# A change to a kernel

A Trainium2 kernel in Tile. Each change is traced through the code before it is run; then its result is given, and at the end why.

## The inputs

From the reference program:

~~~python
D_MODEL = 1024
BATCH = 1
SEQ = 512
DEPTH = 1
N_META = 16
BLOCK = 128
PAD_FRONT = BLOCK - N_META
N_HEADS = 8
QK_NOPE = 64
QK_ROPE = 32
V_DIM = 64
Q_LORA = 256
KV_LORA = 128
ROPE_THETA = 10000.0
ATTN_SCALE = (QK_NOPE + QK_ROPE) ** -0.5
ATTN_WIDTH = N_HEADS * V_DIM
CONV_DIM = 512
CONV_GROUPS = 8
CONV_W = 3
MIX_WIDTH = ATTN_WIDTH + CONV_DIM
IN_COLS = Q_LORA + KV_LORA + QK_ROPE + 3 * CONV_DIM
SPLITS = [Q_LORA, Q_LORA + KV_LORA, Q_LORA + KV_LORA + QK_ROPE,
          Q_LORA + KV_LORA + QK_ROPE + CONV_DIM, Q_LORA + KV_LORA + QK_ROPE + 2 * CONV_DIM]
N_GROUPS = 4
EXPERTS_PER_GROUP = 8
N_EXPERTS = N_GROUPS * EXPERTS_PER_GROUP
TOP_K = 2
D_FF = 256
EPS = 1e-6
NEG_INF = -1e30
kernel_name = "hymba_mla_shortconv_hier_moe"
_drawn_inputs = setup_inputs
def setup_inputs(seed: int = 0) -> dict:
    key = jax.random.key(seed)
    ks = jax.random.split(key, 32)
    f32 = jnp.float32
    def nrm(k, shape, fan_in):
        return jax.random.normal(k, shape, f32) * (fan_in ** -0.5)
    def gain(k, shape):
        return 1.0 + 0.05 * jax.random.normal(k, shape, f32)
    L = DEPTH
    return {
        "x": jax.random.normal(ks[0], (BATCH, SEQ, D_MODEL), f32),
        "positions": jnp.broadcast_to(jnp.arange(SEQ, dtype=jnp.int32), (BATCH, SEQ)),
        "meta_tokens": jax.random.normal(ks[1], (N_META, D_MODEL), f32),
        "pre_mix_norm": gain(ks[2], (L, D_MODEL)),
        "w_in": nrm(ks[3], (L, D_MODEL, IN_COLS), D_MODEL),
        "q_norm": gain(ks[4], (L, Q_LORA)),
        "w_uq": nrm(ks[5], (L, Q_LORA, N_HEADS * (QK_NOPE + QK_ROPE)), Q_LORA),
        "kv_norm": gain(ks[6], (L, KV_LORA)),
        "w_ukv": nrm(ks[7], (L, KV_LORA, N_HEADS * (QK_NOPE + V_DIM)), KV_LORA),
        "conv_w": nrm(ks[8], (L, CONV_W, CONV_DIM), CONV_W),
        "attn_out_norm": gain(ks[9], (L, ATTN_WIDTH)),
        "conv_out_norm": gain(ks[10], (L, CONV_DIM)),
        "w_out": nrm(ks[11], (L, MIX_WIDTH, D_MODEL), MIX_WIDTH),
        "post_mix_norm": gain(ks[12], (L, D_MODEL)),
        "pre_ffn_norm": gain(ks[13], (L, D_MODEL)),
        "w_group_router": nrm(ks[14], (L, D_MODEL, N_GROUPS), D_MODEL),
        "b_group_router": 0.01 * jax.random.normal(ks[15], (L, N_GROUPS), f32),
        "w_expert_router": nrm(ks[16], (L, D_MODEL, N_EXPERTS), D_MODEL),
        "b_expert_router": 0.01 * jax.random.normal(ks[17], (L, N_EXPERTS), f32),
        "w_gate": nrm(ks[18], (L, N_EXPERTS, D_MODEL, D_FF), D_MODEL),
        "w_up": nrm(ks[19], (L, N_EXPERTS, D_MODEL, D_FF), D_MODEL),
        "w_down": nrm(ks[20], (L, N_EXPERTS, D_FF, D_MODEL), D_FF),
        "w_sh_gate": nrm(ks[21], (L, D_MODEL, D_FF), D_MODEL),
        "w_sh_up": nrm(ks[22], (L, D_MODEL, D_FF), D_MODEL),
        "w_sh_down": nrm(ks[23], (L, D_FF, D_MODEL), D_FF),
        "post_ffn_norm": gain(ks[24], (L, D_MODEL)),
    }
def setup_inputs(seed=0):
    import zlib
    import numpy as np
    out = dict(_drawn_inputs(seed))
    spreads = {}
    factors = {'b_group_router': 82.935, 'b_expert_router': 3.627}
    for name, (base, spread) in spreads.items():
        noise = np.random.default_rng([zlib.crc32(name.encode()), seed]).standard_normal(out[name].shape)
        drawn = base * np.exp(spread * noise) if base else spread * noise
        out[name] = __import__('jax').numpy.asarray(drawn.astype(out[name].dtype))
    for name, factor in factors.items():
        out[name] = (out[name] * factor).astype(out[name].dtype)
    return out
~~~

## The kernel

This version passes the check below. Parts that the changes do not touch are left out, as marked.

~~~python
from contextlib import ExitStack
import concourse.bass as bass
import concourse.tile as tile
from concourse import mybir
from concourse.bass import ds
from concourse._compat import with_exitstack
F32 = mybir.dt.float32
F32R = mybir.dt.float32r
BF = mybir.dt.bfloat16
I32 = mybir.dt.int32
AF = mybir.ActivationFunctionType
OP = mybir.AluOpType
AX = mybir.AxisListType
ENG = mybir.EngineType
IOA = bass.IndirectOffsetOnAxis
P = 128
D = 1024
NT = 4
H = 8
SEQ = 512
NMETA = 16
EPS = 1e-6
SCALE = float((64 + 32) ** -0.5)
NE = 32
NP = NE // 2
CAP = 64
BIG = 65536
NEG = -1.0e30
NSLOT = 24
SW = 2056
OVF_AT = 5
HLPAIRS = ((0, 0), (0, 1), (1, 0))
INF = float("inf")
LOG = 0
NBANK = 8
TRACE = None
WARM = 20
AHEAD = 2
OUT_M = 8
K_WO = 1
CONV_FIRST = 12
GLAT = 9.0
OUT_EARLY = 1
LOOK = 3
PIECES = ((0, 512), (512, 768), (768, 1024))
P_ROUTER = 0
P_ROUTE = 1
G_POOL = 3
LAT = 0.13
LAT_FROM_PE = 0.28
LAT_TO_PE = 0.2
GROUPS = ((0, 3), (3, 4))
POOL_M = 4
class Progress:
    def __init__(self):
        self.t = dict.fromkeys(("PE", "DVE", "ACT", "POOL", "SP", "DMA"), 0.0)
        self.seen = {}
    @staticmethod
    def span(ap):
        if ap.space == bass.MemoryType.DRAM:
            return ap.name, 0, 1, 0, 1
        t = ap.tensor
        shape = list(t.shape)
        row = 1
        for q in shape[1:]:
            row *= q
        size = mybir.dt.size(ap.dtype)
        dims = list(ap.ap)
        p0, lo = divmod(int(ap.offset), row)
        hi = lo + 1 + sum(abs(s) * (n - 1) for s, n in dims[1:])
        return ap.name, lo * size, hi * size, p0, p0 + dims[0][1]
    def when(self, ap, write=False, eng="PE"):
        name, lo, hi, p0, p1 = self.span(ap)
        t = 0.0
        for a, b, q0, q1, end, w, e in self.seen.get(name, ()):
            if (w or write) and a < hi and lo < b and q0 < p1 and p0 < q1:
                if e != eng:
                    end += LAT_FROM_PE if e == "PE" else LAT_TO_PE if eng == "PE" else LAT
                elif e != "PE" and not write:
                    end += LAT
                t = max(t, end)
        return t
    def mark(self, ap, end, write, eng=None):
        name, lo, hi, p0, p1 = self.span(ap)
        old = self.seen.get(name, [])
        if write:
            old = [r for r in old if not (lo <= r[0] and r[1] <= hi and p0 <= r[2] and r[3] <= p1)]
        self.seen[name] = old[-60:] + [(lo, hi, p0, p1, end, write, eng)]
    def last(self, tile):
        return max([r[4] for r in self.seen.get(tile.name, ())], default=0.0)
    def cost(self, eng, op, outs, ins):
        n = max(q.free_size() for q in outs + ins)
        psum = any(q.space == bass.MemoryType.PSUM for q in outs + ins)
        if eng == "ACT":
            return 0.06 + n / 1200
        if eng == "POOL":
            return 0.13 + n * (0.0008 if op in ("memset", "iota") else 0.0023 if n > 16 else 0.18)
        if op == "reciprocal":
            return 0.06 + n * 0.006
        fast = op in ("tensor_copy", "tensor_scalar", "memset") and not psum
        return 0.065 + n / (1920 if fast else 960)
    def note(self, eng, op, a, k, cost=None):
        def ap(q):
            return hasattr(q, "tensor") and hasattr(q, "ap")
        k = dict(k)
        outs = [q for q in (k.pop("accum_out", None), k.pop("out", None)) if q is not None]
        a = list(a)
        if not any(True for q in outs if q is not None) or (a and ap(a[0]) and "out" not in k and len(outs) < 2 and op
                                                           not in ("indirect_dma_start",)):
            if a and ap(a[0]):
                outs.append(a.pop(0))
        ins = [q for q in list(a) + list(k.values()) if ap(q)]
# ... lines 113 to 117 left out
        by = "DMA" if "dma" in op else eng
# ... lines 119 to 134 left out
    def __init__(self, real, name, progress):
        self.real, self.name, self.progress = real, name, progress
    def __getattr__(self, op):
        f = getattr(self.real, op)
        def call(*a, **k):
            r = f(*a, **k)
            self.progress.note(self.name, op, a, k)
            return r
        return call
@with_exitstack
def hymba_kernel(ctx: ExitStack, tc: tile.TileContext, xT, xmT, x, meta, cpk, pos, wqkv, wconv, wuq, wukv,
                 wout, we, g_mix, g_ffn, g_post, wr, br, out):
    nc = tc.nc
    cp = ctx.enter_context(tc.tile_pool(name="cp", bufs=1))
    wk = ctx.enter_context(tc.tile_pool(name="wk", bufs=2))
    sl = ctx.enter_context(tc.tile_pool(name="sl", bufs=NSLOT))
    pp = ctx.enter_context(tc.tile_pool(name="pp", bufs=NBANK, space=bass.MemoryType.PSUM))
    dr = ctx.enter_context(tc.tile_pool(name="dr", bufs=1, space=bass.MemoryType.DRAM))
    ctx.enter_context(tc.manual_schedule())
    PR = Progress()
    V, S, G, Y = (Engine(e, n, PR) for e, n in ((nc.vector, "DVE"), (nc.scalar, "ACT"), (nc.gpsimd, "POOL"),
                                                (nc.sync, "SP")))
    T = nc.tensor
    class Slots:
        avail = [0.0] * NSLOT
        keep = NSLOT
        queue = []
        have = {}
    def log(what):
        if LOG:
            print(f"{PR.t['PE']:7.1f} {len(Slots.avail):3d} {Slots.keep:3d} {what} {len(Slots.have)}")
    def slot(name, dt=F32):
        assert Slots.avail, (name, list(Slots.have))
        t = sl.tile([P, SW], dt, name=name, tag="w")
        PR.mark(t, Slots.avail.pop(0), True)
        log("+ " + name)
        return t
    def pump():
        while Slots.queue and len(Slots.avail) > (Slots.keep if Slots.queue[0][3] is None else 1):
            if Slots.queue[0][3] and not Slots.queue[0][3]():
                break
            name, src, n, _ = Slots.queue.pop(0)
            t = slot(f"ld {name}")
            Y.dma_start(t[:, :n] if len(src.shape) == 2 else t[:, :n].rearrange("p (q d) -> p q d", q=2), src)
            Slots.have[name] = t
    def rel(*tiles):
        Slots.avail += [PR.last(t) for t in tiles]
        log(f"- {len(tiles)}")
        pump()
    def keep(n):
        Slots.keep = n
        pump()
    def got(name):
        if name not in Slots.have:
            raise RuntimeError(f"{name} is not loaded: free {len(Slots.avail)}, keep {Slots.keep}")
        return Slots.have.pop(name)
    banks = []
    held = []
    def done(t):
        if t in held:
            return INF
        r = PR.seen.get(t.name, ())
        w = max([q[4] for q in r if q[5]], default=0.0)
        e = max([q[4] for q in r if not q[5]], default=-1.0)
        return e if e >= w else INF
    def bank(name):
        t = pp.tile([P, 512], F32, name=name, tag="ps")
        if len(banks) >= NBANK:
            old = min(banks, key=done)
            assert done(old) < INF, (name, [b.name for b in banks])
            PR.mark(t, done(old), True)
            banks.remove(old)
        banks.append(t)
        return t
    def small(shape, name, dt=F32, bufs=1):
        return wk.tile(shape, dt, name=name, bufs=bufs)
    work = []
    def spawn(gen, prio):
        work.append([prio, len(work), None, gen])
        work.sort(key=lambda w: w[0])
    def run(until=None):
        while work and not (until and until()):
            now = PR.t["PE"]
            best, soon = None, INF
            pump()
            for w in work:
# ... lines 221 to 225 left out
            if best is None:
                raise RuntimeError(f"no work can go on: {[(w[0], w[3].__name__) for w in work]} {cv} {rt} "
                                   f"{len(Slots.avail)} {Slots.keep} {list(Slots.have)} {Slots.queue[:2]}")
            PR.t["PE"] = max(now, soon)
            try:
# ... lines 231 to 233 left out
    def at(*aps):
        return lambda: max(PR.when(a) for a in aps)
    def free_bank(n=1):
        def f():
            if len(banks) + n <= NBANK:
                return 0.0
            return sorted(done(b) for b in banks)[len(banks) + n - NBANK - 1]
        return f
    def room(n):
        return lambda: 0.0 if len(Slots.avail) >= n else INF
    def loaded(*names):
        return lambda: 0.0 if all(n in Slots.have for n in names) else INF
    def flag(d, *names):
        return lambda: 0.0 if all(n in d for n in names) else INF
    def idle(*eng):
        return lambda: max(PR.t[e] for e in eng) - 0.5
    def every(*needs):
        return lambda: max(f() for f in needs)
    def pe(f, cost, o, *ins, **kw):
        f(o, *ins, **kw)
        PR.note("PE", "mm", (o,) + ins, {}, cost)
    def mm(o, l, r, **kw):
        n = r.free_size()
        cost = max(4 * n / 2400, 0.19) if r.dtype == F32 else max(n / 2400, 0.107 if r.dtype == F32R else 0.055)
        pe(T.matmul, cost, o, l, r, **kw)
    def mm3(o, l, r, start=True, stop=True):
        for n, (a, b) in enumerate(HLPAIRS):
            mm(o, l[a], r[b], start=(start and n == 0), stop=(stop and n == 2))
    def cols(o, l, r, n, **kw):
        pe(T.matmul, max(4 * r.free_size() / 2400, 0.19) / n, o, l, r, **kw)
    def tr(o, i, idn=None):
        pe(T.transpose, 0.107, o, i, ident if idn is None else idn)
    def copy(o, i):
        n = o.free_size()
        if max(PR.t["ACT"], PR.t["PE"]) + 0.06 + n / 1200 <= max(PR.t["DVE"], PR.t["PE"]) + 0.065 + n / 960:
            S.activation(o, i, AF.Copy)
        else:
            V.tensor_copy(o, i)
    cv = {"m": 0}
    rt = {}
    t_d = dr.tile([SEQ, D], F32, name="t_d")
    h_d = dr.tile([SEQ, D], F32, name="h_d")
    XW = 514
    ck = cp.tile([P, cpk.shape[1]], F32, name="ck")
    G_PRE, G_Q, G_KV, G_AO, G_CO, C_W = 0, 8, 10, 11, 15, 19
    posi = cp.tile([P, NT], I32, name="posi")
    mt = slot("mt")
    xmr, xmg = (mt[:, D + i * P:D + (i + 1) * P].rearrange("p (k m) -> p k m", k=8) for i in range(2))
    m1 = slot("m1")
    vm, SMs = m1[:, 0:512], m1[:, 512:1024].rearrange("p (c h m) -> p c h m", c=NT, h=8)
    kmT = m1[:, 1024:1280].rearrange("p (h m) -> p h m", h=8)
    junk = m1.bitcast(BF)[:, 2 * 1280:2 * 1280 + D]
    xr = [slot(f"xr{i}") for i in range(2)]
    wq = [slot(f"wq{i}") for i in range(2)]
    for a, b in ((0, 1), (1, 2), (2, 4), (4, 6), (6, 8)):
        i, o = a // 4, a // 4 * 4
        Y.dma_start(wq[i][:, (a - o) * 416:(b - o) * 416], wqkv[:, a * 416:b * 416])
        if a == 0:
            S.dma_start(ck, cpk)
        Y.dma_start(xr[i][:, (a - o) * XW:(b - o) * XW], xT[:, a * XW:b * XW])
        if a == 2:
            Y.dma_start(xmr, xmT.rearrange("p (k m) -> p k m", k=8))
    xs = [slot(f"xs{i}") for i in range(2)]
    xh, xl = [slot(f"xh{i}", F32R) for i in range(2)], [slot(f"xl{i}", F32R) for i in range(2)]
    wqh, wql = [slot(f"wqh{i}", F32R) for i in range(2)], [slot(f"wql{i}", F32R) for i in range(2)]
    for q in range(2):
        Y.dma_start(xs[0][:, q * D:(q + 1) * D], x[q * P:(q + 1) * P, :])
    def queue_load(name, src, n=2048, ok=None):
        Slots.queue.append((name, src, n, ok))
    queue_load("conv0", wconv[0], ok=lambda: True)
    pump()
    Y.dma_start(mt[:NMETA, :D], meta)
    Y.dma_start(posi, pos)
    for q in range(2):
        Y.dma_start(xs[1][:, q * D:(q + 1) * D], x[(2 + q) * P:(3 + q) * P, :])
    queue_load("ukv", wukv, 1024, ok=lambda: True)
    queue_load("uq", wuq, ok=lambda: True)
    pump()
    for i in range(1, 6):
        queue_load(f"conv{i}", wconv[i], ok=lambda i=i: cv["m"] >= 2 * i - 4 and "go" in cv)
    for i in (2, 3, 0, 1):
        queue_load(f"out{i}", wout[:, i * 2048:(i + 1) * 2048],
                   ok=lambda i=i: cv["m"] >= OUT_M and ("att" in cv or i >= 2 and OUT_EARLY))
    pairs = [(j, j + NP) for j in range(NP)]
    for g in [(NE,)] + pairs:
        for i in range(3):
            if g == pairs[-1] and i == 2:
                queue_load("gp", g_post[None, :].to_broadcast([P, D]), D)
                for q in range(2):
                    queue_load(f"hb{q}", h_d[q * 256:(q + 1) * 256, :].rearrange("(q p) d -> p q d", p=P))
                for a, b in PIECES:
                    for e in g:
                        queue_load((e, 2, a), we[e, 2].rearrange("p (h f n) -> p h f n", h=2, f=2)[
                            :, a // 512, :, a % 512:a % 512 + b - a], 2 * (b - a))
                continue
            for e in g:
                queue_load((e, i), we[e, i])
    jp = small([P, P], "jp", I32)
    G.iota(jp, pattern=[[1, P]], base=0, channel_multiplier=-1)
    onesb = cp.tile([P, P], BF, name="onesb")
    V.memset(onesb, 1.0)
    ident = cp.tile([P, P], F32, name="ident")
    V.tensor_scalar(ident, jp, 0.0, None, op0=OP.is_equal)
    identb = cp.tile([P, P], BF, name="identb")
    V.tensor_copy(identb, ident)
    maskb = cp.tile([P, P], BF, name="maskb")
    V.tensor_scalar(maskb, jp, 0.0, NEG, op0=OP.is_gt, op1=OP.mult)
    upb = cp.tile([P, P], BF, name="upb")
    V.tensor_scalar(upb, jp, 0.0, None, op0=OP.is_gt)
    ones = cp.tile([P, 1], F32, name="ones")
    G.memset(ones, 1.0)
    neghalf = cp.tile([P, 16], F32, name="neghalf")
    G.memset(neghalf, -0.5)
    iot = cp.tile([P, SEQ], F32, name="iot")
    G.iota(iot, pattern=[[1, SEQ]], base=0, channel_multiplier=0, allow_small_or_imprecise_dtypes=True)
    iop = iot[:, 0:P]
    invf = cp.tile([P, 16], F32, name="invf")
    for i in range(16):
        G.memset(invf[:, i:i + 1], float(1.0 / (10000.0 ** (2 * i / 32.0))))
    G.memset(m1[:, 1024:1280], 0.0)
    sgn = cp.tile([P, NE], F32, name="sgn")
    G.memset(sgn[:, :NP], -1.0)
    G.memset(sgn[:, NP:], 1.0)
    desc = cp.tile([P, NE], F32, name="desc")
    G.iota(desc, pattern=[[-1, NE]], base=NE, channel_multiplier=0, allow_small_or_imprecise_dtypes=True)
    val = cp.tile([P, 2, NT, 2], F32, name="val")
    G.iota(val[:, :, :, 0], pattern=[[0, 2], [P, NT]], base=-BIG, channel_multiplier=1,
           allow_small_or_imprecise_dtypes=True)
    def rstd(o, ssq, invd):
        n = ssq.free_size()
        v = small([P, 16], "rst", bufs=4)
        V.tensor_scalar(v[:, :n], ssq, invd, EPS, op0=OP.mult, op1=OP.add)
        G.tensor_tensor(o, v[:, :n], neghalf[:, :n], op=OP.pow)
    def split_half(raw, q, name, g=None, lo=None):
        t = slot(name, F32R)
        src, hi = raw[:, q * 1024:(q + 1) * 1024], t.bitcast(F32)[:, :1024]
        if g is None:
            S.activation(t[:, :1024], src, AF.Copy)
            lo = lo or (V if PR.t["DVE"] + 1.2 < PR.t["POOL"] + 2.4 else G)
            lo.tensor_tensor(t[:, 1024:2048], src, hi, op=OP.subtract)
        else:
            S.activation(t[:, :1024], src, AF.Copy, scale=g)
            V.scalar_tensor_tensor(t[:, 1024:2048], src, g, hi, op0=OP.mult, op1=OP.subtract)
        return t
    kvs = slot("kvs", F32R)
    xmhl = kvs[:, 1280:1536].rearrange("p (a k m) -> p a k m", a=2, k=8)
    def xk(k, hl):
        return (xh, xl)[hl][k // 4][:, (k % 4) * XW:(k % 4 + 1) * XW]
    def wqk(k, hl):
        return (wqh, wql)[hl][k // 4][:, (k % 4) * 416:(k % 4 + 1) * 416]
# ... lines 384 to 387 left out
    for k in range(8):
        i, o = k // 4, (k % 4) * XW
        g = ck[:, G_PRE + k:G_PRE + k + 1]
        if k < 2 or k % 2 == 0:
            w0, w1 = (k % 4) * 416, (k % 4 + (1 if k < 2 else 2)) * 416
            S.activation(wqh[i][:, w0:w1], wq[i][:, w0:w1], AF.Copy)
# ... lines 394 to 397 left out
        for t in range(NT):
            mm3(pq[t][:, :416], [xk(k, a)[:, 2 + t * P:2 + (t + 1) * P] for a in range(2)],
                [wqk(k, a) for a in range(2)], k == 0, k == 7)
    V.tensor_tensor(xmg, xmr, ck[:, G_PRE:G_PRE + 8][:, :, None].to_broadcast([P, 8, NMETA]), op=OP.mult)
    V.tensor_copy(xmhl[:, 0], xmg)
    V.tensor_sub(xmhl[:, 1], xmg, xmhl.bitcast(F32)[:, 0])
# ... lines 404 to 406 left out
    ssc = cp.tile([P, NT], F32, name="ssc")
    rc = cp.tile([P, NT], F32, name="rc")
    conv_w, conv_raw = {}, {}
    def conv_split(m):
        if m % 2 == 0:
            conv_raw[m // 2] = got(f"conv{m // 2}")
        conv_w[m] = split_half(conv_raw[m // 2], m % 2, "cw", lo=None if m >= POOL_M else V)
        if m % 2 == 1:
            rel(conv_raw[m // 2])
    def conv_split_gen():
        for m in range(2, 12):
            yield lambda: (INF if m > cv["m"] + AHEAD or not Slots.avail or
                           (m % 2 == 0 and f"conv{m // 2}" not in Slots.have) else
                           max(PR.t["ACT"] - 0.5, PR.when(Slots.have[f"conv{m // 2}"]) if m % 2 == 0 else 0.0))
            conv_split(m)
    def conv_gen():
        cv["h"], cv["l"] = slot("cvh", F32R), slot("cvl", F32R)
        ctmp = slot("ctmp")
        gcS, y, gbS, cvt = ctmp[:, 0:514], ctmp[:, 514:1026], ctmp[:, 1026:1538], ctmp[:, 1538:2050]
        sqa = e2[:, 3 * XW:3 * XW + 512]
        for f in range(4):
            cw = [ck[:, C_W + 3 * f + q:C_W + 3 * f + q + 1] for q in range(3)]
            for kind in range(3):
                m = 3 * f + kind
                parts = ((0, 256), (256, 514)) if kind < 2 else ((2, 514),)
                yield every(flag(conv_w, m), free_bank(len(parts)))
                w = conv_w[m]
                yield at(w)
                ps = [bank("pc") for _ in parts]
                for k in range(8):
                    for q, (a, b) in enumerate(parts):
                        mm3(ps[q][:, :b - a], [w[:, o * 1024 + k * P:o * 1024 + (k + 1) * P] for o in range(2)],
                            [xk(k, o)[:, a:b] for o in range(2)], k == 0, k == 7)
                    yield
                rel(w)
                cv["m"] = m + 1
                for q, (a, b) in enumerate(parts):
                    if kind == 0:
                        V.tensor_tensor(gcS[:, a:b], ps[q][:, :b - a], R[:, 1, a:b], op=OP.mult)
                    elif kind == 1:
                        V.tensor_tensor(u[:, a:b], ps[q][:, :b - a], gcS[:, a:b], op=OP.mult)
                if kind == 1:
                    V.tensor_scalar(y, u[:, 0:512], cw[0], None, op0=OP.mult)
                    V.scalar_tensor_tensor(y, u[:, 1:513], cw[1], y, op0=OP.mult, op1=OP.add)
                    V.scalar_tensor_tensor(y, u[:, 2:514], cw[2], y, op0=OP.mult, op1=OP.add)
                elif kind == 2:
                    V.tensor_tensor(gbS, ps[0], R[:, 0, 2:514], op=OP.mult)
                    V.tensor_tensor(cvt, gbS, y, op=OP.mult)
                    o = slice(f * 512, (f + 1) * 512)
                    S.activation(cv["h"][:, o], cvt, AF.Copy)
                    V.tensor_tensor(cv["l"][:, o], cvt, cv["h"].bitcast(F32)[:, o], op=OP.subtract)
                    S.activation(gbS if f else sqa, cvt, AF.Square)
                    if f:
                        (V if f == 3 else G).tensor_tensor(sqa, sqa, gbS, op=OP.add)
        rel(*xh, *xl, ctmp)
        cv["cv"] = True
        yield every(at(sqa), free_bank())
        ps = bank("pss")
        for c in range(NT):
            mm(ps[:, c:c + 1], sqa[:, c * P:(c + 1) * P], ones, start=True, stop=True)
        V.tensor_copy(ssc, ps[:, :NT])
        rstd(rc, ssc, 1.0 / 512)
        rel(e2)
        cv["rc"] = True
    ssx = cp.tile([P, 16], F32, name="ssx")
# ... lines 472 to 477 left out
    r = cp.tile([P, 5], F32, name="r")
# ... lines 479 to 481 left out
    R = e2[:, 0:2 * XW].rearrange("p (a n) -> p a n", a=2)
# ... lines 483 to 495 left out
    def kh(h):
        return kT[h // 4][:, (h % 4) * 512:(h % 4 + 1) * 512]
    def qh(h):
        return qT[h // 4][:, (h % 4) * 512:(h % 4 + 1) * 512]
    def r_gen():
        yield at(r)
        tr(pqm[:, 256:256 + NMETA], r[:NMETA, 4:5].to_broadcast([NMETA, P]), ident[:NMETA, :NMETA])
        pr = bank("pr")
        for t in range(NT):
            tr(pr[:, t * P:(t + 1) * P], r[:, t:t + 1].to_broadcast([P, P]))
        V.tensor_copy(R[:, 0, 0:2], pqm[:, 270:272])
        V.tensor_copy(R[:, 0, 2:514], pr)
        V.tensor_tensor(R[:, 1], R[:, 0], R[:, 0], op=OP.mult)
        cv["R"] = True
    def krot_gen():
        for h in range(1, H):
            yield idle("POOL")
            G.tensor_copy(kh(h)[64:128], kh(0)[64:128])
        cv["krot"] = True
    def low_gen():
# ... lines 516 to 614 left out
        PI = 3.1415925
# ... lines 616 to 690 left out
    nmm = cp.tile([P, NT, 8], F32, name="nmm")
    steps = [(c, h) for c in range(NT) for h in range(H)]
    OUTP, stat, PTS, A = {}, {}, {}, {}
    sst = cp.tile([P, NT, 4], F32, name="sst")
    def pt(i):
        return A["p"][:, (i % LOOK) * 512:(i % LOOK) * 512 + (steps[i][0] + 1) * P]
    def qk(i):
# ... lines 698 to 702 left out
        if h == 0:
            stat[c] = (small([P, 8], "nm", bufs=2), small([P, 2, 8], "sm", bufs=2))
        nm, sm = stat[c]
        V.tensor_reduce(nm[:, h:h + 1], ps[:, :n], axis=AX.X, op=OP.max, negate=True)
        V.tensor_tensor(nm[:, h:h + 1], nm[:, h:h + 1], nmm[:, c, h:h + 1], op=OP.min)
        S.activation(pt(i), ps[:, :n], AF.Exp, bias=nm[:, h:h + 1], accum_out=sm[:, 0, h:h + 1])
        if h == H - 1:
            pm3 = SMs[:, c]
            V.tensor_tensor(pm3, pm3, nm[:, :, None].to_broadcast([P, 8, NMETA]), op=OP.add)
            S.activation(pm3, pm3, AF.Exp)
            V.tensor_reduce(sm[:, 1, :], pm3, axis=AX.X, op=OP.add)
            V.tensor_add(sm[:, 0, :], sm[:, 0, :], sm[:, 1, :])
            V.reciprocal(sm[:, 1, :], sm[:, 0, :])
            V.tensor_copy(A["ac"].rearrange("p (h d) -> p h d", h=8), sm[:, 1, :, None].to_broadcast([P, 8, 64]))
    def ptr(i):
        c, h = steps[i]
        n = (c + 1) * P
        ps = bank("pT")
        for b in range(c + 1):
            tr(ps[:, b * P:(b + 1) * P], pt(i)[:, b * P:(b + 1) * P])
        PTS[i] = A["t"][:, (i % 4) * 512:(i % 4) * 512 + n]
        copy(PTS[i], ps[:, :n])
    def pv(i):
        c, h = steps[i]
        if h == 0:
            OUTP[c] = bank("pO")
        for b in range(c + 1):
            for q in range(2):
                cols(OUTP[c][q * 64:(q + 1) * 64, (h // 2) * P:(h // 2 + 1) * P],
                     vt[0][:, b * 512 + (h + q) * 64:b * 512 + (h + q + 1) * 64], PTS[i + q][:, b * P:(b + 1) * P], 2,
                     start=(h == 0 and b == 0), stop=False, skip_group_check=True)
    def attn_gen():
        yield every(flag(cv, "meta", "krot"), room(4), lambda: 0.0 if cv["m"] >= CONV_FIRST else INF)
        A["a"], A["b"] = slot("att"), slot("att2")
        A["t"], A["p"] = A["a"], A["b"][:, 0:1536]
        A["ac"], A["m"] = A["b"][:, 1536:2048], m1[:, 1792:1792 + P]
        A["mg"] = [slot("mgh", F32R), slot("mgl", F32R)]
        for i in range(LOOK):
            yield free_bank()
            qk(i)
        for i, (c, h) in enumerate(steps):
            yield every(at(pt(i)), free_bank())
            ptr(i)
            if i + LOOK < len(steps):
                if steps[i + LOOK][1] == H - 1 and steps[i + LOOK][0]:
                    yield flag(cv, ("fin", steps[i + LOOK][0] - 1))
                yield free_bank()
                qk(i + LOOK)
            if h % 2 == 0 and i:
                yield every(at(PTS[i - 2], PTS[i - 1]), free_bank())
                pv(i - 2)
                if h == 0:
                    spawn(finish(c - 1), 1)
        yield at(PTS[i - 1], PTS[i])
        pv(i - 1)
        rel(*kT, *qT, *vt, A["a"])
        cv["att"] = True
        spawn(finish(NT - 1), 1)
    def finish(c):
        ac, pmT, mg = A["ac"], A["m"], A["mg"]
        yield every(at(ac), free_bank(2))
        pb = bank("prb")
        for i in range(4):
            tr(pb[:, i * P:(i + 1) * P], ac[:, i * P:(i + 1) * P])
        S.activation(ac, pb, AF.Copy)
        pb = bank("pmT")
        tr(pb[:, :P], SMs[:, c].rearrange("p h m -> p (h m)"))
        V.tensor_copy(pmT, pb[:, :P])
        yield at(pmT)
        for i in range(4):
            mm(OUTP[c][:, i * P:(i + 1) * P], vm[:, i * P:(i + 1) * P], pmT, start=False, stop=True,
               skip_group_check=True)
        V.tensor_tensor(ac, OUTP[c], ac, op=OP.mult)
        o = slice(c * 512, (c + 1) * 512)
        S.activation(mg[0][:, o], ac, AF.Copy)
        V.tensor_tensor(mg[1][:, o], ac, mg[0].bitcast(F32)[:, o], op=OP.subtract)
        S.activation(ac, ac, AF.Square)
        V.tensor_reduce(pmT, ac.rearrange("p (i n) -> p n i", i=4), axis=AX.X, op=OP.add)
        spawn(attn_out_gen(c, [m[:, o] for m in mg]), 4)
        yield every(at(pmT), free_bank())
        ps = bank("pas")
        mm(ps[:, :1], pmT, ones, start=True, stop=True)
        rstd(sst[:, c, 0:1], ps[:, :1], 1.0 / 512)
        cv["fin", c] = True
        if c == NT - 1:
            rel(A["b"])
    wo = {}
    mixs = []
    def out_split_gen():
        for k in (4, 5, 6, 7, 0, 1, 2, 3):
            n = f"out{k // 2}"
            yield every(loaded(n), room(1 if k % 4 else K_WO), idle("ACT", "DVE"))
            o = G_AO + k if k < 4 else G_CO + k - 4
            wo[k] = split_half(Slots.have[n], k % 2, "wo", ck[:, o:o + 1])
            if k % 2:
                rel(got(n))
    def mix(c):
        return mixs[c // 2][:, (c % 2) * D:(c % 2 + 1) * D]
    def conv_out_gen():
        yield every(flag(cv, "cv"), flag(wo, 4, 5, 6, 7), room(2))
        mixs.extend(slot(f"mix{i}") for i in range(2))
        yield at(cv["h"], cv["l"], *(wo[k] for k in range(4, 8)))
        for c in range(NT):
            for half in range(2):
                yield free_bank()
                ps = bank("pco")
                for k in range(4):
                    mm3(ps, [cv[a][:, k * 512 + c * P:k * 512 + (c + 1) * P] for a in "hl"],
                        [wo[4 + k][:, b * 1024 + half * 512:b * 1024 + (half + 1) * 512] for b in range(2)],
                        k == 0, k == 3)
                    yield
                yield flag(cv, "rc")
                S.activation(mix(c)[:, half * 512:(half + 1) * 512], ps, AF.Copy, scale=rc[:, c:c + 1])
            cv["co", c] = True
        rel(*(wo[k] for k in range(4, 8)), cv["h"], cv["l"])
    tTs = []
    wrt = cp.tile([P, 8 * 36], F32, name="wrt")
    Y.dma_start(wrt, wr)
    brt = cp.tile([1, 36], F32, name="brt")
    Y.dma_start(brt, br[None, :])
    late = {}
    def tT(k, a, b):
        return tTs[k // 4][:, (k % 4) * 512 + a:(k % 4) * 512 + b]
    def late_gen():
        yield every(flag(cv, "cv"), flag(wo, *range(8)), lambda: 0.0 if len(mixs) else INF, room(7))
        late["gb"], late["x0"], late["x1"] = slot("gb"), slot("x0"), slot("x1")
        Y.dma_start(late["gb"][:, :D], g_mix[None, :].to_broadcast([P, D]))
        Y.dma_start(late["gb"][:, D:2 * D], g_ffn[None, :].to_broadcast([P, D]))
        for c in range(NT):
            Y.dma_start(tt(c), x[c * P:(c + 1) * P, :])
        tTs.extend(slot(f"tT{i}") for i in range(2))
        rt["rs"], sh["hs"] = slot("rs"), slot("hs")
        keep(0)
    def tt(c):
        return late[f"x{c // 2}"][:, (c % 2) * D:(c % 2 + 1) * D]
    def attn_out_gen(c, mg):
        yield every(flag(wo, *range(4)), flag(cv, ("co", c)), flag(late, "gb"))
        if c:
            yield flag(cv, ("done", c - 1))
        yield at(*mg, *(wo[k] for k in range(4)))
        ss = small([P, 4], "ss", bufs=2)
        m = mix(c)
        for half in range(2):
            yield free_bank()
            ps = bank("pao")
            for k in range(4):
                mm3(ps, [mg[a][:, k * P:(k + 1) * P] for a in range(2)],
                    [wo[k][:, b * 1024 + half * 512:b * 1024 + (half + 1) * 512] for b in range(2)], k == 0, k == 3)
                yield
            yield flag(cv, ("fin", c))
            o = slice(half * 512, (half + 1) * 512)
            V.scalar_tensor_tensor(m[:, o], ps, sst[:, c, 0:1], m[:, o], op0=OP.mult, op1=OP.add)
            S.activation(junk[:, :512], m[:, o], AF.Square, accum_out=ss[:, half:half + 1])
            (V if c + half >= G_POOL else G).tensor_tensor(m[:, o], m[:, o], late["gb"][:, o], op=OP.mult)
        cv["done", c] = True
        if c == NT - 1:
            keep(1)
            rel(*(wo[k] for k in range(4)), *A["mg"])
            rt["xg"] = slot("xg")
            keep(0)
        spawn(chain_gen(c, ss), 0 if c == NT - 1 else 1)
    def chain_gen(c, ss):
        gb, m = late["gb"], mix(c)
        yield at(ss)
        V.tensor_tensor(ss[:, 2:3], ss[:, 0:1], ss[:, 1:2], op=OP.add)
        rstd(sst[:, c, 1:2], ss[:, 2:3], 1.0 / D)
        yield at(sst[:, c, 1:2], m)
        V.scalar_tensor_tensor(m, m, sst[:, c, 1:2], tt(c), op0=OP.mult, op1=OP.add)
        S.activation(junk, m, AF.Square, accum_out=ss[:, 3:4])
        Y.dma_start(h_d[c * P:(c + 1) * P, :], m)
        yield at(ss[:, 3:4])
        rstd(sst[:, c, 2:3], ss[:, 3:4], 1.0 / D)
        yield at(sst[:, c, 2:3])
        V.scalar_tensor_tensor(tt(c), m, sst[:, c, 2:3], gb[:, D:2 * D], op0=OP.mult, op1=OP.mult)
        Y.dma_start(t_d[c * P:(c + 1) * P, :], tt(c))
        spawn(router_gen(c), 0 if c == NT - 1 else P_ROUTER)
    def router_gen(c):
        for q in range(2):
            yield every(at(tt(c)), free_bank())
            ps = bank("ptT")
            for k in range(4):
                tr(ps[:, k * P:(k + 1) * P], tt(c)[:, (4 * q + k) * P:(4 * q + k + 1) * P])
            S.activation(tTs[q][:, :2048].rearrange("p (k n) -> p k n", k=4)[:, :, c * P:(c + 1) * P],
                         ps.rearrange("p (k n) -> p k n", k=4), AF.Copy)
        cv["tT", c] = True
        if "lg" not in rt:
            yield free_bank()
            rt["lg"] = bank("plg")
            held.append(rt["lg"])
        ps = rt["lg"][:, c * 36:(c + 1) * 36]
        yield at(*(tT(k, c * P, (c + 1) * P) for k in (0, 4)))
        mm(ps, ones[0:1].to_broadcast([1, P]), brt, start=True, stop=False)
        for k in range(8):
            mm(ps, tT(k, c * P, (c + 1) * P), wrt[:, k * 36:(k + 1) * 36], start=False, stop=k == 7)
        cv["lg", c] = True
        if c == NT - 1:
            keep(4)
            rel(*late.values(), *mixs, m1)
            rt["wk"], rt["ys"] = slot("wk"), slot("ys", F32R)
            sh["out"] = [slot(f"sho{i}") for i in range(2)]
            keep(0)
    sh = {}
    def acc(c):
        return sh["out"][c // 2][:, (c % 2) * D:(c % 2 + 1) * D]
    def shared_gen():
        yield every(loaded((NE, 0), (NE, 1)), flag(sh, "hs"))
        w = [got((NE, i)) for i in range(2)]
        hs_ = sh["hs"]
        for c in range(NT):
            yield flag(cv, ("tT", c))
            yield every(at(*w, *(tT(k, c * P, (c + 1) * P) for k in (0, 4))), free_bank(2))
            ps = bank("psh")
            for g in range(4):
                for k in range(8):
                    o = (k % 4) * 512 + (g % 2) * 256 + (g // 2) * P
                    mm(ps[:, g * P:(g + 1) * P], w[k // 4][:, o:o + P], tT(k, c * P, (c + 1) * P),
                       start=(k == 0), stop=(k == 7))
                    yield
            S.activation(hs_[:, c * 512:(c + 1) * 512], ps, AF.Copy)
        yield flag(cv, ("lg", NT - 1))
        rel(*w, *tTs)
        yield every(flag(rt, "exp"), loaded((NE, 2)))
        wd = got((NE, 2))
        hs = hs_[:, :2048].rearrange("p (c f g n) -> p c f g n", c=NT, f=2, g=2)
        for f in range(2):
            S.activation(hs[:, :, f, 0], hs[:, :, f, 0], AF.Silu)
            V.tensor_tensor(hs[:, :, f, 1], hs[:, :, f, 1], hs[:, :, f, 0], op=OP.mult)
        yield at(hs_, wd)
        for c in range(NT):
            for half in range(2):
                yield free_bank(2)
                ps = bank("psd")
                for f in range(2):
                    mm(ps, hs[:, c, f, 1], wd[:, half * 1024 + f * 512:half * 1024 + (f + 1) * 512],
                       start=f == 0, stop=f == 1)
                copy(acc(c)[:, half * 512:(half + 1) * 512], ps)
        rel(hs_, wd)
        sh["done"] = True
    oh = cp.tile([P, 2, NT, NE], BF, name="oh")
    rowp = cp.tile([P, 2, NT], F32, name="rowp")
    rowb = cp.tile([P, 2, NT], F32, name="rowb")
    cnt = cp.tile([P, NE], F32, name="cnt")
    idx = cp.tile([P, NP], I32, name="idx")
    tok = cp.tile([P, NP], F32, name="tok")
    wgt = cp.tile([P, NP], F32, name="wgt")
    sel = cp.tile([P, SEQ], F32R, name="sel")
    def route():
        yield flag(rt, "rs", "lg")
        rs, pos_ = rt["rs"], [0]
        def tmp(*shape):
            n = 1
            for q in shape:
                n *= q
            v = rs[:, pos_[0]:pos_[0] + n]
            pos_[0] += n
            return v if len(shape) == 1 else v.rearrange(
                "p (a b) -> p a b" if len(shape) == 2 else "p (a b c) -> p a b c",
                **dict(zip("abc", shape[:-1])))
        d4 = desc[:, NE - 4:NE]
# ... lines 962 to 965 left out
        for a, b in GROUPS:
            yield flag(cv, ("lg", b - 1))
            if b == NT:
                G.memset(rt["xg"], 0.0)
            c, n, at0 = slice(a, b), b - a, pos_[0]
            lg = rt["lg"][:, :NT * 36].rearrange("p (c e) -> p c e", c=NT)
            lgg, lge = lg[:, c, 0:4], lg[:, c, 4:36]
            def eq(o, src, m, op=OP.is_equal, by=None):
                k = src.shape[2]
                if n == 1 and by is None:
                    V.tensor_scalar(o[:, 0], src[:, 0], m, None, op0=op)
                elif n == 1:
                    V.scalar_tensor_tensor(o[:, 0], src[:, 0], m, by, op0=op, op1=OP.mult)
                else:
                    V.tensor_tensor(o, src, m[:, :, None].to_broadcast([P, n, k]), op=op)
                    if by is not None:
                        V.tensor_tensor(o, o, by[:, None, :].to_broadcast([P, n, k]), op=OP.mult)
            def best(e, x, src, m, by):
                V.tensor_reduce(m, src, axis=AX.X, op=OP.max)
                eq(e, src, m, by=by)
                V.tensor_reduce(x, e, axis=AX.X, op=OP.max)
            wait = (lambda: None) if b == NT else (lambda: idle("DVE"))
            yield wait()
            e4, pen, x = tmp(n, 4), tmp(n, 4), tmp(n)
# ... lines 990 to 1065 left out
    xg, ov = [], {}
    def gather(j):
        G.indirect_dma_start(out=xg[j % 2], out_offset=None, in_=t_d, in_offset=IOA(ap=idx[:, j:j + 1], axis=0),
                             bounds_check=SEQ - 1, oob_is_err=False)
    def xpose(src, dst):
        for q in range(2):
            ps = bank("pxt")
            for k in range(4):
                tr(ps[:, k * P:(k + 1) * P], src[:, (4 * q + k) * P:(4 * q + k + 1) * P])
            S.activation(dst[:, q * 512:(q + 1) * 512], ps, AF.Copy)
    def hidden(ps, w, sg, hd):
        S.activation(sg, ps[:, :256], AF.Silu)
        V.scalar_tensor_tensor(hd, sg, w, ps[:, 256:], op0=OP.mult, op1=OP.mult)
    def hidden_t(hd, ht):
        ps = bank("pht")
        for f in range(2):
            tr(ps[:, f * P:(f + 1) * P], hd[:, f * P:(f + 1) * P])
        S.activation(ht, ps[:, :256], AF.Copy)
    HALF = [slice(half * 512, (half + 1) * 512) for half in range(2)]
    def y_out(ps, y, o):
        S.activation(y[:, o], ps, AF.Copy)
        V.tensor_tensor(y[:, D + o.start:D + o.stop], ps, y.bitcast(F32)[:, o], op=OP.subtract)
    def combine(y, sel, o, c):
        ps = bank("pcb")[:, :o.stop - o.start]
        for a in range(2):
            mm(ps, sel[:, c * P:(c + 1) * P], y[:, a * D + o.start:a * D + o.stop], start=a == 0, stop=a == 1)
        t = acc(c)[:, o]
        V.tensor_tensor(t, ps, t, op=OP.add)
    def col2(ps, l, r, start, stop):
        for q in range(2):
            cols(ps[q * 64:(q + 1) * 64], l[:, q * 64:(q + 1) * 64], r[q], 2, start=start, stop=stop)
    def overflow_tables():
        rs = rt["rs"]
# ... lines 1099 to 1113 left out
        novf = cp.tile([P, 1], I32, name="novf")
# ... lines 1115 to 1126 left out
        eid = cp.tile([P, 16], I32, name="eid")
        V.tensor_copy(eid, ef)
        code = cp.tile([P, 8], F32, name="code")
# ... lines 1130 to 1188 left out
    def pairs_gen():
        ys, wk_ = rt["ys"], rt["wk"]
        xt_ = wk_[:, :D]
        sg, hd, ht = (wk_[:, D + q * 256:D + (q + 1) * 256] for q in range(3))
        yield every(at(xg[0]), free_bank(2))
        xpose(xg[0], xt_)
        gather(2)
        for j, es in enumerate(pairs):
# ... lines 1197 to 1202 left out
            for i in range(2):
# ... lines 1204 to 1208 left out
                for k in range(4):
                    col2(ps, xt_[:, (4 * i + k) * P:(4 * i + k + 1) * P],
                         [w[q][:, k * 512:(k + 1) * 512] for q in range(2)], i + k == 0, i + k == 4)
                if j == OVF_AT and i == 0:
                    keep(5)
                rel(*w)
            hidden(ps, wgt[:, j:j + 1], sg, hd)
            if j == 1:
                yield flag(sh, "done")
            if j and j not in (OVF_AT + 1, NP - 1):
                for c in range(NT):
                    yield every(at(ys), free_bank())
                    combine(ys, sel, HALF[0], c)
            yield every(at(hd), free_bank())
            hidden_t(hd, ht)
            if j and j not in (OVF_AT + 1, NP - 1):
                for c in range(NT):
                    yield free_bank()
                    combine(ys, sel, HALF[1], c)
            V.tensor_scalar(sel, iot, tok[:, j:j + 1], None, op0=OP.is_equal)
            if j + 1 < NP:
                yield every(at(xg[(j + 1) % 2]), free_bank(2))
                xpose(xg[(j + 1) % 2], xt_)
            if j + 3 < NP:
                gather(j + 3)
            if j == NP - 1:
                spawn(last_gen(es), 5)
                return
            yield every(loaded(*((e, 2) for e in es)), free_bank(2))
# ... lines 1238 to 1248 left out
    def down(half, ht, w):
        ps = bank("pdn")
        for f in range(2):
            col2(ps, ht[:, f * P:(f + 1) * P], [w[q][:, f * 512:(f + 1) * 512] for q in range(2)], f == 0, f == 1)
        y_out(ps, rt["ys"], HALF[half])
    def last_gen(es):
        ys, ht = rt["ys"], rt["wk"][:, D + 512:D + 768]
        ss, rf = small([P, len(PIECES) * NT], "ssf"), small([P, NT], "rf")
        var = [small([P, NT], "var", bufs=2) for _ in range(2)]
        jk = small([P, 512], "jk", BF)
        yield every(loaded("gp", "hb0", "hb1"), room(2))
        gp, hb = got("gp"), [got("hb0"), got("hb1")]
        tm = [slot(f"tm{q}") for q in range(2)]
        def tmc(c, o=slice(0, D)):
            return tm[c // 2][:, c % 2 * D:(c % 2 + 1) * D][:, o]
        def square(a, i, c):
            k = i * NT + c
            S.activation(jk[:, :a.free_size()], a, AF.Square, accum_out=ss[:, k:k + 1])
            v = var[i % 2][:, c:c + 1]
            if i:
                V.scalar_tensor_tensor(v, ss[:, k:k + 1], 1.0 / D, var[1 - i % 2][:, c:c + 1], op0=OP.mult, op1=OP.add)
            else:
                V.tensor_scalar(v, ss[:, k:k + 1], 1.0 / D, EPS, op0=OP.mult, op1=OP.add)
            return v
        def post(i, c, o):
            a = acc(c)[:, o]
            yield at(a)
            G.tensor_tensor(tmc(c, o), a, gp[:, o], op=OP.mult)
            square(a, i, c)
        for i, (a, b) in enumerate(PIECES):
            o, n = slice(a, b), b - a
            yield every(loaded(*((e, 2, a) for e in es)), free_bank(2))
            w = [got((e, 2, a)) for e in es]
            last = i == len(PIECES) - 1
            if last:
                yield every(free_bank(NT + 1), at(*(acc(c)[:, o] for c in range(NT))))
                pa = [bank("pca") for c in range(NT)]
                held.extend(pa)
                for c in range(NT):
                    mm(pa[c][:, :n], ident, acc(c)[:, o], start=True, stop=False)
            yield at(*w, ht)
            ps = bank("pdl")
            for f in range(2):
                col2(ps[:, :n], ht[:, f * P:(f + 1) * P], [w[q][:, f * n:(f + 1) * n] for q in range(2)],
                     f == 0, f == 1)
            y_out(ps[:, :n], ys, o)
            rel(*w)
            for c in range(NT):
                yield every(at(ys[:, o], ys[:, D + a:D + b]), free_bank())
                if last:
                    for q in range(2):
                        mm(pa[c][:, :n], sel[:, c * P:(c + 1) * P], ys[:, q * D + a:q * D + b], start=False, stop=q == 1)
                else:
                    combine(ys, sel, o, c)
                    spawn(post(i, c, o), 6)
        for c in range(NT):
            v = square(pa[c][:, :n], i, c)
            V.tensor_tensor(tmc(c, o), pa[c][:, :n], gp[:, o], op=OP.mult)
            G.tensor_tensor(rf[:, c:c + 1], v, neghalf[:, 0:1], op=OP.pow)
        for c in range(NT):
            h = hb[c // 2][:, c % 2 * D:(c % 2 + 1) * D]
            V.scalar_tensor_tensor(h, tmc(c), rf[:, c:c + 1], h, op0=OP.mult, op1=OP.add)
            Y.dma_start(out[c * P:(c + 1) * P, :], h)
    spawn(r_gen(), 0)
    spawn(low_gen(), 1)
    spawn(attn_gen(), 2)
    spawn(conv_split_gen(), 2)
    spawn(out_split_gen(), 3)
    spawn(late_gen(), 3)
    spawn(conv_gen(), 6)
    spawn(conv_out_gen(), 3)
    spawn(route(), P_ROUTE)
    spawn(shared_gen(), 8)
    run()
    return None
def _layout(i):
    import numpy as np
    def cols(w):
        k, n = w.shape
        return np.ascontiguousarray(w.reshape(k // 128, 128, n).transpose(1, 0, 2).reshape(128, -1))
    def feat(g):
        return g.reshape(-1, 128).T
    a = {k: np.asarray(v) for k, v in i.items()}
    x = a["x"][0]
    w_in = a["w_in"][0]
    o = {}
    o["xT"] = cols(np.ascontiguousarray(np.concatenate([a["meta_tokens"][14:16], x]).T))
    o["xmT"] = cols(np.ascontiguousarray(a["meta_tokens"].T))
    o["x"] = np.ascontiguousarray(x)
    o["meta"] = np.ascontiguousarray(a["meta_tokens"])
    cw = a["conv_w"][0].reshape(3, 4, 128).transpose(2, 1, 0).reshape(128, 12)
    o["cpk"] = np.ascontiguousarray(np.concatenate(
        [feat(a["pre_mix_norm"][0]), feat(a["q_norm"][0]), feat(a["kv_norm"][0]), feat(a["attn_out_norm"][0]),
         feat(a["conv_out_norm"][0]), cw], axis=1))
    o["pos"] = np.ascontiguousarray(a["positions"][0].reshape(4, 128).T)
    o["wqkv"] = cols(w_in[:, :416])
    gb, gc, xi = (w_in[:, 416 + 512 * n:928 + 512 * n] for n in range(3))
    tiles = [cols(w[:, f * 128:(f + 1) * 128]) for f in range(4) for w in (gc, xi, gb)]
    o["wconv"] = np.ascontiguousarray(np.stack([np.concatenate(tiles[2 * n:2 * n + 2], axis=1) for n in range(6)]))
    wu = a["w_uq"][0].reshape(256, 8, 96)
    o["wuq"] = cols(np.ascontiguousarray(np.concatenate([wu, wu[:, :, 80:96], wu[:, :, 64:80]], axis=2)
                                         .reshape(256, 1024)))
    wv = a["w_ukv"][0].reshape(128, 8, 128)
    o["wukv"] = np.ascontiguousarray(np.concatenate([wv[:, :, :64].reshape(128, 512), wv[:, :, 64:].reshape(128, 512)],
                                                    axis=1))
# ... lines 1354 to 1363 left out
    o["we"] = we
    for k, n in (("g_mix", "post_mix_norm"), ("g_ffn", "pre_ffn_norm"), ("g_post", "post_ffn_norm")):
        o[k] = np.ascontiguousarray(a[n][0])
    o["wr"] = cols(np.ascontiguousarray(np.concatenate([a["w_group_router"][0], a["w_expert_router"][0]], axis=1)))
    o["br"] = np.concatenate([a["b_group_router"][0], a["b_expert_router"][0]])
    return o
_ORDER = ["xT", "xmT", "x", "meta", "cpk", "pos", "wqkv", "wconv", "wuq", "wukv", "wout", "we", "g_mix", "g_ffn",
          "g_post", "wr", "br"]
def kernel(**inputs):
# ... lines 1373 to 1380 left out
    for name in _ORDER:
        arrays[f"in_{name}_dram"] = lay[name]
        args.append(nc.dram_tensor(f"in_{name}_dram", lay[name].shape, _mybir.dt.from_np(lay[name].dtype),
                                   kind="ExternalInput").ap())
    args.append(nc.dram_tensor("out_0_dram", (SEQ, D), _mybir.dt.float32, kind="ExternalOutput").ap())
# ... lines 1386 to 1390 left out
~~~

## The check

Each version is built for the chip and then run in the instruction-level simulator with its race detector on. The run must end, and the outputs must be finite and agree with the reference within bounds. A version can fail by a data race, a semaphore race, a deadlock, NaN or inf, wrong values, a read of memory that it has not written, or a refusal by the build. The simulator fills memory that was never written with NaN and refuses most reads of bytes that still belong to an earlier tile. Tile gives a tile its slot at its first write; tiles of one tag take their slots in the order in which the code first writes them, while other ready work may be reordered; a deadlock over slots is found when the kernel is built.

## Change 1, to the kernel above

~~~diff
--- before.py
+++ after.py
@@ -40,7 +40,6 @@
 K_WO = 1
 CONV_FIRST = 12
 GLAT = 9.0
-OUT_EARLY = 1
 LOOK = 3
 PIECES = ((0, 512), (512, 768), (768, 1024))
 P_ROUTER = 0
@@ -313,7 +312,7 @@
         queue_load(f"conv{i}", wconv[i], ok=lambda i=i: cv["m"] >= 2 * i - 4 and "go" in cv)
     for i in (2, 3, 0, 1):
         queue_load(f"out{i}", wout[:, i * 2048:(i + 1) * 2048],
-                   ok=lambda i=i: cv["m"] >= OUT_M and ("att" in cv or i >= 2 and OUT_EARLY))
+                   ok=lambda i=i: cv["m"] >= OUT_M and (i >= 2 or "mg" in A))
     pairs = [(j, j + NP) for j in range(NP)]
     for g in [(NE,)] + pairs:
         for i in range(3):
@@ -796,6 +795,7 @@
             wo[k] = split_half(Slots.have[n], k % 2, "wo", ck[:, o:o + 1])
             if k % 2:
                 rel(got(n))
+        keep(0)
     def mix(c):
         return mixs[c // 2][:, (c % 2) * D:(c % 2 + 1) * D]
     def conv_out_gen():
@@ -814,7 +814,16 @@
                 yield flag(cv, "rc")
                 S.activation(mix(c)[:, half * 512:(half + 1) * 512], ps, AF.Copy, scale=rc[:, c:c + 1])
             cv["co", c] = True
+        keep(5)
         rel(*(wo[k] for k in range(4, 8)), cv["h"], cv["l"])
+        late["gb"], late["x0"], late["x1"] = slot("gb"), slot("x0"), slot("x1")
+        Y.dma_start(late["gb"][:, :D], g_mix[None, :].to_broadcast([P, D]))
+        Y.dma_start(tt(0), x[0:P, :])
+        Y.dma_start(late["gb"][:, D:2 * D], g_ffn[None, :].to_broadcast([P, D]))
+        for c in range(1, NT):
+            Y.dma_start(tt(c), x[c * P:(c + 1) * P, :])
+        tTs.extend(slot(f"tT{i}") for i in range(2))
+        keep(0)
     tTs = []
     wrt = cp.tile([P, 8 * 36], F32, name="wrt")
     Y.dma_start(wrt, wr)
@@ -823,16 +832,6 @@
     late = {}
     def tT(k, a, b):
         return tTs[k // 4][:, (k % 4) * 512 + a:(k % 4) * 512 + b]
-    def late_gen():
-        yield every(flag(cv, "cv"), flag(wo, *range(8)), lambda: 0.0 if len(mixs) else INF, room(7))
-        late["gb"], late["x0"], late["x1"] = slot("gb"), slot("x0"), slot("x1")
-        Y.dma_start(late["gb"][:, :D], g_mix[None, :].to_broadcast([P, D]))
-        Y.dma_start(late["gb"][:, D:2 * D], g_ffn[None, :].to_broadcast([P, D]))
-        for c in range(NT):
-            Y.dma_start(tt(c), x[c * P:(c + 1) * P, :])
-        tTs.extend(slot(f"tT{i}") for i in range(2))
-        rt["rs"], sh["hs"] = slot("rs"), slot("hs")
-        keep(0)
     def tt(c):
         return late[f"x{c // 2}"][:, (c % 2) * D:(c % 2 + 1) * D]
     def attn_out_gen(c, mg):
@@ -840,7 +839,7 @@
         if c:
             yield flag(cv, ("done", c - 1))
         yield at(*mg, *(wo[k] for k in range(4)))
-        ss = small([P, 4], "ss", bufs=2)
+        ss = small([P, 4], "ss", bufs=4)
         m = mix(c)
         for half in range(2):
             yield free_bank()
@@ -856,9 +855,9 @@
             (V if c + half >= G_POOL else G).tensor_tensor(m[:, o], m[:, o], late["gb"][:, o], op=OP.mult)
         cv["done", c] = True
         if c == NT - 1:
-            keep(1)
+            keep(3)
             rel(*(wo[k] for k in range(4)), *A["mg"])
-            rt["xg"] = slot("xg")
+            rt["rs"], rt["xg"], sh["hs"] = slot("rs"), slot("xg"), slot("hs")
             keep(0)
         spawn(chain_gen(c, ss), 0 if c == NT - 1 else 1)
     def chain_gen(c, ss):
@@ -1314,7 +1313,6 @@
     spawn(attn_gen(), 2)
     spawn(conv_split_gen(), 2)
     spawn(out_split_gen(), 3)
-    spawn(late_gen(), 3)
     spawn(conv_gen(), 6)
     spawn(conv_out_gen(), 3)
     spawn(route(), P_ROUTE)
~~~

### Trace

1. The hunks, in order.
 - `OUT_EARLY` is removed.
 - The `ok` of `out0`/`out1` becomes `"mg" in A`; that of `out2`/`out3` stays `cv["m"] >= 8`.
 - `out_split_gen` ends with `keep(0)`.
 - `conv_out_gen` ends with `keep(5)`, six releases, five `slot` calls (gb, x0, x1, tT0, tT1; tag "w"), the loads of g_mix, g_ffn and x, and `keep(0)`.
 - `late_gen` is removed, with its `room(7)` wait.
 - The "ss" tag has 4 buffers instead of 2.
 - `attn_out_gen(3)` uses `keep(3)` and takes rs, xg, hs. The spawn of `late_gen` goes.

2. Names. `conv_out_gen` now uses `late`, `tt` and `tTs`. Can it run before they exist? All three are bound in `hymba_kernel` before `run()`, and generators run only inside `run()`. The lambda reads `A` only when `cv["m"] >= OUT_M` holds, and `pump()` calls before `run()` see `cv["m"] = 0`, which short-circuits. `i=i` is bound. No printed line still uses `OUT_EARLY` or `late_gen`. The names resolve.

3. Pump rule: `len(Slots.avail) > (Slots.keep if Slots.queue[0][3] is None else 1)`. `keep` starts at 24, so no expert weight loads until the first `keep(0)`. That call used to come after the late slots were taken; it now comes when `out_split_gen` ends. After it, any free slot goes to expert weights, since roughly a hundred queue entries follow. While the queue lasts, every later explicit taker must therefore either have its slots or raise `keep`.

4. Count of slots when `cv["cv"]` is set. Live by the printed code: m1, kT (2), qT (2), vt (at least 1), e2, cvh, cvl, so 9 or 10 of 24. Added to that are out2/out3 or their splits wo4 to wo7. `att`, `att2`, mgh, mgl take 4, giving 13 or 14. With wo4 to wo7 the total is 17 or 18, and with mix0/mix1 19 or 20. out0 and out1 bring it to 21 or 22, leaving 3 or 2 free.

5. Do wo0 to wo3 fit? With 2 free: wo0 leaves 1, wo1 leaves 0, `rel(got("out0"))` gives 1, wo2 leaves 0. wo3 then needs `room(1)`, which comes from `rel(e2)` after the small `pss` matmuls. With 3 free it fits outright. `keep` is still 24, so no expert load can take that slot. Allocations of the left-out generators are not visible, but those before the end of the convolution are unchanged.

6. Can `out_split_gen` finish, and its `keep(0)` take every slot, before `conv_out_gen` passes `room(2)` for the mixes? That would be fatal, because later releases would be pumped away too. out0 cannot load before `A["mg"]` exists, and `attn_gen` makes it only after `cv["m"] >= CONV_FIRST`, that is 12. After `cv["m"] = 12` there is no yield before `cv["cv"] = True`. So at the first possible out0 split, `conv_out_gen` lacks only wo4 to wo7 and two slots. Those splits come first in `(4, 5, 6, 7, 0, 1, 2, 3)`. Then four more splits follow, each behind `idle("ACT", "DVE")`, and each adds about 0.9 us to ACT. `conv_out_gen` has priority 3 and no engine wait at its first yield, with 5 or more slots free. It should take its mixes in the first gap. The selection lines of `run` are left out, so this is strong but not absolute.

7. The reverse order: can `conv_out_gen` finish while out0/out1 are still unsplit? Its tail would pump down to 5, take 5 and call `keep(0)`. `room(1)` in `out_split_gen` would then starve and `run` would raise. The work of `conv_out_gen` is 4 tiles x 2 halves x 4 k x 3 products = 96 matmuls at 512/2400 = 0.213 us, about 20 us of PE time, interleaved with attention at higher priority. The four splits need about 4 us of ACT and of DVE/POOL, sit at priority 3, and need only moments when ACT and DVE are at most 0.5 us ahead of PE. Attention also loads PE with QK and `c + 1` transposes per step and PV at every second step, so such moments should occur. This is the narrowest point, and a margin of 20 us against four gaps favours the split.

8. Tail of `conv_out_gen` in the usual order. Before it, `keep(0)` has filled the free slots with (NE,0), (NE,1) and perhaps more, so avail is 0. `keep(5)` pumps nothing. `rel` of wo4 to wo7, cvh, cvl gives 6; one expert load goes and 5 stay. gb, x0, x1, tT0, tT1 take exactly 5, and `assert Slots.avail` holds each time. If attention has also ended, its six releases were pumped earlier, which changes nothing here.

9. `attn_out_gen(3)`: `keep(3)`, then `rel` of wo0 to wo3 and mgh, mgl gives 6; three loads go, 3 stay, and rs, xg, hs take 3. `router_gen(3)`: `keep(4)`, `rel` of three late tiles, two mixes and m1 gives 6, 4 stay, and wk, ys, sho0, sho1 take 4. `late.values()` is still exactly gb, x0, x1.

10. Consumers of the moved tiles. `attn_out_gen` waits on `flag(late, "gb")`, set in a block without a yield that also fills x0, x1 and tTs, so `chain_gen` and `router_gen` find them. `route` waits on `flag(rt, "rs", "lg")`, and rs now arrives at the end of `attn_out_gen(3)`, before ("lg", 3), which `chain_gen(3)` alone leads to. xg is made on the same line, ahead of the memset at `b == NT`. `shared_gen` waits for `flag(sh, "hs")`; nothing before `attn_out_gen(3)` waits for shared results. tTs stay until `rel(*w, *tTs)`. Could hs, arriving later, block `router_gen(3)`? It does not wait for shared work. No circular wait appears.

11. Data. g_mix lands in columns 0 to 1023, g_ffn in 1024 to 2047, x rows c*128 onwards in tt(c): the same bytes as before, only in a different DMA order. Tile orders the DMAs against readers. Each new tile takes over a slot whose last access was emitted before its `rel`, so an SP load blocked on a slot waits only for earlier work. `hb0`/`hb1` sit behind 97 queue entries counted from (NE,0); far fewer slots exist before the pairs consume weights, so they still load after the writes of `h_d`.

12. "ss": [128, 4] F32 is 16 bytes per partition, and two more buffers are a small growth. With four, each c has its own, so `chain_gen(c)` running late cannot block `attn_out_gen(c + 2)`. Operands are unchanged.

13. Weighing. No race, no unwritten read and no changed arithmetic was found. The riskiest new access is the run of `slot` calls at the end of `conv_out_gen`, closed by `keep(5)` ahead of the six releases. What remains is the unguarded order between `out_split_gen` and `conv_out_gen` (steps 6 and 7), where a starved `room` would stop the build as a deadlock over slots. The modelled times favour the good order, so the forecast is a pass.

Verdict before the run: it passes the check (chance of passing: 77 in 100).

### Result

The version passed the check.

## Why change 1 passed

A near version deadlocked:

~~~text
DeadlockException: Deadlock detected!
Tile ss_2064 (needed by I-2083, InstActivation from kernel.py::139) is waiting for a slot of tag 'ss' (without tag= or offset=, a tile's tag is its name) of pool 'wk' (bufs=2); all of that tag's slots are held by ss_1994, ss_2027.
If the tiles on a line above must be live at the same time, raise bufs= for their tag or give some of them another tag.
  line 1384, in kernel: with _tile.TileContext(nc) as tc:
~~~

From that version to this one:

~~~diff
--- before.py
+++ after.py
@@ -840,5 +840,5 @@
             yield flag(cv, ("done", c - 1))
         yield at(*mg, *(wo[k] for k in range(4)))
-        ss = small([P, 4], "ss", bufs=2)
+        ss = small([P, 4], "ss", bufs=4)
         m = mix(c)
         for half in range(2):
~~~

The easiest place to break is the small tile in `attn_out_gen`: `ss = small([P, 4], "ss", bufs=4)`. It is first written by the Square with `accum_out=ss[:, half:half + 1]`, but its last accesses are in `chain_gen(c)`: `accum_out=ss[:, 3:4]` and the `rstd` reading it. Between them stand yields on modelled time. Of iteration `c`, `attn_out_gen(c + 1)` waits only for `("done", c)`, set before `chain_gen(c)` is spawned, so no flag ties a third tile's first write to the end of the first chain.

The near version differs only in `bufs=2`. Its message says `ss_2064`, needed by the activation I-2083, waits while `ss_1994` and `ss_2027` hold both slots. The activation is likely that Square of the third `c`, issued ahead of a holder's remaining accesses; the rule that in-order issue closes the cycle is read from `tc.manual_schedule()`, and the message names only the waiting activation and the holders. Four buffers serve the four values of `c`, so no tile waits.

The kernel before the change also had `bufs=2` and passed. It likely relied on `late_gen` issuing the x loads earlier, so chains finished in time; now they follow `conv_out_gen`, and `chain_gen` reads `tt(c)` before `ss[:, 3:4]` is written. That timing link is not run. The deciding rule, that a tag has only `bufs` slots, comes from the message.

On a chip. No chip run of this version is shown, and a pass in the simulator leaves that open.

The trace in hindsight. The forecast was right. Step 12 decided it: "each c has its own". Step 13 nevertheless ranked the `slot` calls as the riskiest access and left the tag out.
Step 6, "with 5 or more slots free", is not supported by step 4's own totals: 17 or 18 live plus out0 and out1 leave 4 or 5, and one more only once `e2` is released.
Step 7, "DVE/POOL", is false: with `g` given, `split_half` uses `V` only.
Step 11, "behind 97 queue entries", is false: 3 + 90 + 4 + `gp` is 98 before `hb0` and 99 before `hb1`.
Step 13, "would stop the build as a deadlock over slots", is false: a starved `room` leaves `best` as None, and `run` raises its own RuntimeError, "no work can go on", as step 7 says.
Steps 6 and 7 guessed at an order that the left-out lines of `run` choose; the pass settles that this order worked in the build. Step 4 guessed at the length of `vt`.

To carry over. When a change delays inputs of a chain that finishes with a small per-iteration tile, under a manual schedule, count how many iterations can write their tile before the first chain's last access is issued, and compare it with that tag's `bufs`.
